# A change to a kernel

A Trainium2 kernel in raw Bass. Each change is traced through the code before it is run; then its result is given, and at the end why.

## The inputs

From the reference program:

~~~python
D_MODEL = 1024
BATCH = 1
SEQ = 256
DEPTH = 2
N_MIXERS = 2
CONV_WIDTH = 3
HEAD_DIM = 64
N_Q_HEADS = D_MODEL // HEAD_DIM
N_KV_HEADS = 4
GROUP = N_Q_HEADS // N_KV_HEADS
WINDOW = 128
BLOCK = 128
D_FF = ((8 * D_MODEL // 3 + 255) // 256) * 256
QKV_WIDTH = (N_Q_HEADS + 2 * N_KV_HEADS) * HEAD_DIM
N_CONV_LAYERS = (DEPTH + 1) // 2
N_ATTN_LAYERS = DEPTH // 2
EPS = 1e-6
DEPTH_2 = 1
N_HEADS = 8
HEAD_DIM_2 = D_MODEL // N_HEADS
ATTN_WIDTH = N_HEADS * HEAD_DIM_2
ROT_DIM = HEAD_DIM_2 // 4
ROPE_THETA = 500000.0
MOBA_BLOCK = 256
MOBA_TOPK = 3
Q_CHUNK = 32
LRU_WIDTH = D_MODEL
LRU_BLOCKS = 4
LRU_BLOCK_WIDTH = LRU_WIDTH // LRU_BLOCKS
CONV_WIDTH_2 = 4
LRU_C = 8.0
D_FF_2 = 4 * D_MODEL
NORM_EPS = 1e-6
MASK_VALUE = -1e30
SPLITS = (ATTN_WIDTH, 2 * ATTN_WIDTH, 3 * ATTN_WIDTH,
          3 * ATTN_WIDTH + LRU_WIDTH, 3 * ATTN_WIDTH + 2 * LRU_WIDTH,
          3 * ATTN_WIDTH + 2 * LRU_WIDTH + D_MODEL)
IN_COLS = 3 * ATTN_WIDTH + 2 * LRU_WIDTH + 2 * D_MODEL
def setup_inputs(seed=0):
    out = dict(first_inputs(seed))
    for name, value in second_inputs(seed + 1).items():
        if name != "x":
            out[name + "_2"] = value
    return out
def setup_inputs(seed=0):
    import zlib
    import numpy as np
    out = dict(_drawn_inputs(seed))
    spreads = {}
    factors = {'attn_q_gain': 5.0,
     'attn_k_gain': 4.958,
     'attn_sinks': 27.234,
     'conv_b_2': 3.382,
     'b_rg_a_2': 58.897,
     'b_rg_i_2': 33.669,
     'mlp_post_norm_2': 2.728}
    for name, (base, spread) in spreads.items():
        noise = np.random.default_rng([zlib.crc32(name.encode()), seed]).standard_normal(out[name].shape)
        drawn = base * np.exp(spread * noise) if base else spread * noise
        out[name] = jnp.asarray(drawn.astype(out[name].dtype))
    for name, factor in factors.items():
        out[name] = (out[name] * factor).astype(out[name].dtype)
    return out
~~~

## The kernel

This version passes the check below. Parts that the changes do not touch are left out, as marked.

~~~python
from contextlib import ExitStack
import concourse.bass as bass
from concourse import mybir
import numpy as np
F32 = mybir.dt.float32
F32R = mybir.dt.float32r
ACT = mybir.ActivationFunctionType
ALU = mybir.AluOpType
AX = mybir.AxisListType
P = 128
TOK = 256
D = 1024
KT = D // P
WARMING = 5
EPS = 1e-6
# ... lines 16 to 22 left out
PIECE = 8 * P
# ... lines 24 to 31 left out
B0, T0 = {}, {}
_b = _t = 0
for _name, _n in BODIES:
    B0[_name], T0[_name] = _b, _t
# ... lines 36 to 57 left out
def vec_columns():
    at, out = 0, {}
# ... lines 60 to 68 left out
PAIRS1 = HEADS1 // 2
# ... lines 70 to 72 left out
def build(nc, bias_in_dram, x_in, stream, vecs_in, sinks_in, cons_in, out):
    with ExitStack() as ctx:
        sb = lambda n, s, d=F32: ctx.enter_context(nc.sbuf_tensor(n, s, d))
        sem = lambda n: ctx.enter_context(nc.semaphore(n))
        raw = sb("raw", [P, 4, 2 * PIECE])
        whi = sb("whi", [P, 4, 8, P], F32R)
        wlo = sb("wlo", [P, 4, 8, P], F32R)
        x = sb("x", [P, KT, TOK])
        xa = sb("xa", [P, KT, 2, TOK], F32R)
        xb = sb("xb", [P, KT, 2, TOK], F32R)
        spill = sb("spill", [P, 4, TOK])
        z = sb("z", [P, 4, TOK])
        act1 = sb("act1", [P, 2, TOK])
        gate = sb("gate", [P, 2, TOK])
        sq = sb("sq", [P, 2, TOK])
        ssum = sb("ssum", [P, TOK])
        lnms = sb("lnms", [P, TOK])
        rbc = sb("rbc", [P, TOK])
# ... lines 91 to 97 stand in the diff
        nlam8 = sb("nlam8", [P, KT])
        rtmp = sb("rtmp", [ROWS, 2, TOK])
        rcos = sb("rcos", [P, TOK])
        rsin = sb("rsin", [ROWS, TOK])
        upsq = sb("upsq", [P, 4, TOK])
        scratch = sb("scratch", [P, 1])
        lntok = sb("lntok", [P, 4])
        rtok = sb("rtok", [P, 4])
# ... lines 106 to 112 stand in the diff
        mt = region.enter_context(nc.sbuf_tensor("mt", [P, 2, D], F32))
        gb = region.enter_context(nc.sbuf_tensor("gb", [P, D], F32))
        diag = region.enter_context(nc.sbuf_tensor("diag", [P, 2, P], F32))
        msum = region.enter_context(nc.sbuf_tensor("msum", [P, 2, 2], F32))
# ... lines 117 to 121 left out
        u = region0.enter_context(nc.sbuf_tensor("u", [P, KT, TOK + 2], F32))
        cv = region0.enter_context(nc.sbuf_tensor("cv", [P, KT, TOK], F32))
        region0.close()
        region1 = ExitStack()
        sb1 = lambda n, s: region1.enter_context(nc.sbuf_tensor(n, s, F32))
        qkv = sb1("qkv", [P, 12, TOK])
# ... lines 128 to 139 stand in the diff
        sb2 = lambda n, s: region2.enter_context(nc.sbuf_tensor(n, s, F32))
        q2 = sb2("q2", [P, HEADS2, TOK])
        k2 = sb2("k2", [P, HEADS2, TOK])
        vtok2 = sb2("vtok2", [P, 2, D])
        xl = sb2("xl", [P, KT, TOK + 3])
        xc = sb2("xc", [P, KT, TOK])
        rr = sb2("rr", [P, KT, TOK])
        g2 = sb2("g2", [P, KT, TOK])
        ga = sb2("ga", [P, KT, TOK])
        gl = sb2("gl", [P, KT, TOK])
        sc2 = sb2("sc2", [P, 2, 3 * P])
        pr2 = sb2("pr2", [P, 2, 3 * P])
        pt2 = sb2("pt2", [P, 2, 3 * P])
        region2.close()
        mix = q2
# ... lines 155 to 160 stand in the diff
        ones_in = sem("ones_in")
        vecs_loaded = sem("vecs_loaded")
        x_loaded = [sem(f"x_loaded{i}") for i in range(4)]
        first_raw = [[sem(f"first_raw{i}_{c}") for c in range(2)] for i in range(1, 4)]
# ... lines 165 to 169 left out
        lo_ready = sem("lo_ready")
        piece_done = sem("piece_done")
# ... lines 172 to 176 left out
        emptied = sem("emptied")
# ... lines 178 to 189 left out
        tap_ready = sem("tap_ready")
        conv_step = sem("conv_step")
        cv_ready = sem("cv_ready")
# ... lines 193 to 199 stand in the diff
        head_ln = sem("head_ln")
        head_inv = sem("head_inv")
        k_ready = sem("k_ready")
        v_turned = sem("v_turned")
        v_ready = sem("v_ready")
# ... lines 205 to 211 stand in the diff
        normed = sem("normed")
        probs = sem("probs")
# ... lines 214 to 220 stand in the diff
        lam_step = sem("lam_step")
        lam_act = sem("lam_act")
        tables_ready = sem("tables_ready")
# ... lines 224 to 308 left out
        def _(sp):
            for i in range(4):
                sp.dma_start(x[:, 2 * i:2 * i + 2, :], x_in[:, 2 * i:2 * i + 2, :]).then_inc(x_loaded[i], 16)
                for c in QUARTERS[i]:
                    at = chunk_offset(c)
                    src = stream[at:at + 2 * P * PIECE].rearrange("(p n) -> p n", p=P)
# ... lines 315 to 317 left out
            def load(b, h, offset, size, waits):
# ... lines 319 to 325 left out
                src = stream[bass.ds(offset, P * size)].rearrange("(p n) -> p n", p=P)
# ... lines 327 to 375 left out
        def _(pe):
            def blocks(slot, X, tiles, dst, first, last, at=0):
                narrow = dst[:, 0:TOK]
                for i0 in range(0, len(tiles), 2):
                    pair = [(i, tiles[i]) for i in range(i0, min(i0 + 2, len(tiles)))]
                    for i, k in pair:
                        if dst.shape[1] == 2 * TOK:
                            pe.matmul(dst, whi[:, slot, at + i, :], X[:, k, :, :], start=first and i == 0, stop=False)
                        else:
                            pe.matmul(narrow, whi[:, slot, at + i, :], X[:, k, 0, :], start=first and i == 0,
                                      stop=False)
                            pe.matmul(narrow, whi[:, slot, at + i, :], X[:, k, 1, :], start=False, stop=False)
                    for i, k in pair:
                        ins = pe.matmul(narrow, wlo[:, slot, at + i, :], X[:, k, 0, :],
                                        start=False, stop=last and i == len(tiles) - 1)
                return ins
            ring = bank[0:4]
            def acc(i, wide=False):
                return ring[i % 4][:, 0:2 * TOK if wide else TOK]
# ... lines 395 to 410 left out
            def unit(slot, X, k0, t, dst, first, last):
                cols = slice(t * P, (t + 1) * P)
# ... lines 413 to 418 left out
            def first_body(name, X, norm, split, split_at, order):
                seen = 0
                for step in order:
                    if step == "norm":
                        if norm is not None:
                            stat(norm)
                        continue
                    a, b, p = step
                    n, tile = 4 * B0[name] + p, T0[name] + p
                    if a == 0:
                        pe.wait_ge(lo_ready, n + 1)
                        if tile >= 4:
                            pe.wait_ge(emptied, tile - 3)
                    for k in range(a, b):
                        if k >= seen:
                            pe.wait_ge(split, split_at + k + 1)
                            seen = k + 1
                        ins = blocks(p, X, [k], acc(p, name in S0), k == 0, k == KT - 1, at=k)
                    if b == KT:
                        ins.then_inc(piece_done, 1)
# ... lines 439 to 470 left out
            def quarters_body():
# ... lines 472 to 474 left out
                for a, b, p in order:
# ... lines 476 to 478 left out
                    else:
                        pe.wait_ge(lo_ready, 2 * c + 2)
                    pe.wait_ge(split_lo, SPLIT["mix0"] + b)
                    ins = blocks(p, xa, range(a, b), acc(p, True), a == 0, b == KT, at=a)
                    if b == KT:
                        ins.then_inc(piece_done, 1)
# ... lines 485 to 487 left out
            pe.wait_ge(small_in, 32)
            def c_tiles():
                for i in range(8):
                    pe.wait_ge(lo_ready, 4 * B0["c"] + i + 1)
                    pe.wait_ge(emptied, T0["c"] + i - 3)
                    blocks(i % 4, xa, range(8), acc(i), True, True).then_inc(piece_done, 1)
# ... lines 494 to 499 left out
            def head_sums(t):
                j = t if t < 2 else t - 2
                pe.wait_ge(head_sq, j + 1)
                if t < 2:
                    pe.matmul(bank[ATT + t][:, 0:TOK], con("half", P), sq[:, t, :],
                              start=True, stop=True).then_inc(head_stat, 1)
                else:
                    pe.wait_ge(head_ln, 2 if t == 4 else t - 2)
                    if t >= 7:
                        pe.wait_ge(pt_ready, t - 6)
                    for tb in range(2):
                        at = HSUM + 2 * tb
                        ins = pe.matmul(bank[ATT][:, at:at + 2], sq[:, t % 2, tb * P:(tb + 1) * P],
                                        con("half", P)[:, 0:P:P // 2], start=True, stop=True)
                    ins.then_inc(head_stat, 1)
            def q_tile(t, half):
                if half == 0:
                    pe.wait_ge(lo_ready, 4 * B0["qkv"] + t + 1)
                    pe.wait_ge(emptied, T0["qkv"] + t - 1)
                ins = blocks(t % 4, xa, range(4 * half, 4 * half + 4), q_bank(t), half == 0, half == 1, at=4 * half)
                if half == 1:
                    ins.then_inc(piece_done, 1)
            first_body("qkv", xa, NORM["mix1"], split_lo, SPLIT["mix1"], STAIR)
            for half in range(2):
                q_tile(4, half)
            head_sums(0)
            head_sums(1)
# ... lines 527 to 538 stand in the diff
                pe.wait_ge(emptied, T0["qkv"] + 4 + i + 1)
                for cols, q_cols, k_cols in ((slice(0, P), slice(0, P), slice(0, P)),
                                             (slice(P, 3 * P), slice(P, 2 * P), slice(0, 2 * P))):
                    for h in range(2):
                        rows = slice(64 * h, 64 * h + 64)
                        ins = pe.matmul(bank[h][:, cols], qkv[rows, 4 + i, q_cols],
# ... lines 545 to 605 stand in the diff
            gated_down("dn1", SPLIT["hid1"])
            def scores2(i):
                h = PAIRS1 + i
                pe.wait_ge(roped, 8 + i + 1)
                if i >= 2:
                    pe.wait_ge(masked, h - 1)
                else:
                    pe.wait_ge(rg_emptied, 16)
                b = bank[ATT + i % 2]
# ... lines 615 to 617 left out
            def turn2(i):
                h = PAIRS1 + i
# ... lines 620 to 628 left out
            def values2(i):
                h = PAIRS1 + i
                pe.wait_ge(pt_ready, h + 1)
                pe.wait_ge(emptied, T0["v2"] + (2 if i < 4 else 4))
                if i >= 1:
                    pe.wait_ge(att_lo, h)
                o = bank[OUT]
                v = [vtok2[:, tb, i * HD2:(i + 1) * HD2] for tb in range(2)]
                pt = pt2[:, i % 2, :]
                pe.matmul(o[:, 0:P], v[0], pt[:, 0:P], start=True, stop=True)
                pe.matmul(o[:, P:2 * P], v[0], pt[:, P:2 * P], start=True, stop=False)
                pe.matmul(o[:, P:2 * P], v[1], pt[:, 2 * P:3 * P], start=False, stop=True).then_inc(att_out, 1)
# ... lines 641 to 648 left out
            for r in range(4, AT["ba"]):
                n = R0 + r
                pe.wait_ge(lo_ready, n + 1)
                if AT["rg"] <= r < AT["v2"]:
# ... lines 653 to 655 left out
                    if part == 0:
                        pe.wait_ge(rbc_ready, NORM["pre2"] + 1)
                        pe.wait_ge(taps, 3 * KT)
# ... lines 659 to 663 left out
                    ins.then_inc(piece_done, 1)
# ... lines 665 to 729 left out
        def _(act):
            def round_weights(b, p, kts=8, free=True):
# ... lines 732 to 736 left out
                src = raw[:, slot, (p % 2) * kts * P:(p % 2 + 1) * kts * P]
# ... lines 738 to 752 left out
            ring = bank[0:4]
# ... lines 754 to 837 left out
            def gated_up(name, norm, layer):
                base = 22 * layer
                def body(i):
                    for p in range(4):
# ... lines 842 to 850 left out
                        else:
                            act.wait_ge(hval_ready, base + 2 * i + p - 1)
                            act.activation(hid[:, 2 * i + p - 2, 0, :], z[:, p, :], ACT.Copy).then_inc(split_hi, 1)
                body(0)
                repeat(act, 10, lambda i: body(i + 1))
            def gated_down(name, gain, norm):
                act.preload_act_table_set(LOGS)
                for q in range(24):
# ... lines 859 to 865 left out
                    if c == 2:
                        act.wait_ge(emptied, T0[name] + 4 * g + 2 + m + 1)
# ... lines 868 to 871 left out
            def head_square(t):
                j = t if t < 2 else t - 2
                act.wait_ge(emptied, T0["qkv"] + t + 1)
                if j >= 2:
                    act.wait_ge(head_stat, j - 1)
                else:
                    act.wait_ge(sq_added, SQ0[NORM["mix1"] + 1])
                act.activation(sq[:, t % 2, :], qkv[:, t, :], ACT.Square).then_inc(head_sq, 1)
            def head_rstd(i):
                cols = slice(4 * i, 4 * i + 4)
                act.wait_ge(head_stat, 3 + i)
                act.activation(lnq[:, cols], bank[ATT][:, HSUM:HSUM + 4], ACT.Ln, scale=1.0 / HD1,
                               bias=EPS).then_inc(head_ln, 1)
                act.wait_ge(head_ln, 3 + i)
                act.activation(rq[:, cols], lnq[:, cols], ACT.Exp, scale=-0.5).then_inc(head_inv, 1)
            for t in range(6):
# ... lines 888 to 891 left out
                next_weights(4 * B0["qkv"] + t)
                if t not in (2, 3):
                    head_square(t)
                if t == 4:
                    for j in range(2):
                        act.wait_ge(head_stat, j + 1)
                        act.activation(lnk[:, j, :], bank[ATT + j][:, 0:TOK], ACT.Ln, scale=1.0 / HD1, bias=EPS)\
# ... lines 899 to 918 stand in the diff
                    act.wait_ge(att_out, i)
                for h in range(2):
                    ins = act.activation(pt1[:, h, :], bank[ATT + h][:, 0:3 * P], ACT.Copy)
# ... lines 922 to 945 stand in the diff
                act.wait_ge(negmax, h + 1)
                if i >= 2:
                    act.wait_ge(pt_turned, h - 1)
                act.activation(pr[:, s, 0:P], sc[:, s, 0:P], ACT.Exp, bias=nmx[:, s, 0:1],
                               accum_out=den[:, s, 0:1])
                act.activation(pr[:, s, P:3 * P], sc[:, s, P:3 * P], ACT.Exp, bias=nmx[:, s, 1:2],
                               accum_out=den[:, s, 1:2]).then_inc(exped, 1)
            def copy_turned(i, pt):
                h = PAIRS1 + i
# ... lines 955 to 957 left out
                act.activation(pt[:, i % 2, :], bank[STAT][:, 0:3 * P], ACT.Copy).then_inc(pt_ready, 1)
# ... lines 959 to 961 left out
            def beside(r):
                if 0 <= r - CONV_AT < 16:
                    t = (r - CONV_AT) // 2
                    if r % 2 == 0:
                        act.wait_ge(emptied, T0["x2"] + t + 1)
# ... lines 967 to 969 left out
                        act.activation(conv_acc(t), xl[:, t, 0:TOK], ACT.Identity, scale=vec("conv2", t),
                                       bias=vec("convb2", t)).then_inc(tap0, 1)
                    if r % 2 == 0 and t >= 1:
                        act.wait_ge(taps, 3 * t)
                        act.activation(xb[:, t - 1, 0, :], xc[:, t - 1, :], ACT.Copy).then_inc(xc_hi, 1)
                if r == CONV_AT + 16:
                    act.wait_ge(taps, 24)
                    act.activation(xb[:, 7, 0, :], xc[:, 7, :], ACT.Copy).then_inc(xc_hi, 1)
                for first, at in ((0, AT["q2"] + 1), (8, AT["k2"] + 1)):
                    if 0 <= r - at < 8:
                        j = first + r - at
                        src, t = ring[j % 4], j % 8
                        act.wait_ge(emptied, T0["q2" if j < 8 else "k2"] + t + 1)
# ... lines 983 to 986 left out
                        act.activation(rtmp[32:48, j % 2, :], src[0:16, 0:TOK], ACT.Copy).then_inc(rot_out, 1)
                if 0 <= r - AT["v2"] < 16:
                    t, odd = divmod(r - AT["v2"], 2)
                    if not odd:
# ... lines 991 to 996 left out
                        act.activation(rr[:, t, :], rr[:, t, :], ACT.Exp, scale=nlam8[:, t:t + 1]).then_inc(a_ready, 1)
# ... lines 998 to 1000 left out
                if r - AT["v2"] in (16, 17):
                    half = slice(0, 6) if r == AT["v2"] + 16 else slice(6, KT)
                    act.wait_ge(m_step, 6 if r == AT["v2"] + 16 else KT)
# ... lines 1004 to 1020 left out
            for r in range(AT["ba"]):
                n = R0 + r
                if AT["rg"] <= r < AT["v2"]:
# ... lines 1024 to 1026 left out
                    for m in range(4):
                        t = 4 * (part % 2) + m
                        act.activation((rr if part < 2 else ga)[:, t, :], rg_acc(part, m), ACT.Sigmoid,
                                       bias=vec("ba" if part < 2 else "bi", t)).then_inc(rg_emptied, 1)
# ... lines 1031 to 1142 left out
        def _(dve):
            def rest_weights(b, p, kts=8, free=True):
# ... lines 1145 to 1148 left out
                src = raw[:, slot, (p % 2) * kts * P:(p % 2 + 1) * kts * P]
# ... lines 1150 to 1165 left out
            ring = bank[0:4]
            def acc(i):
                return ring[i % 4][:, 0:TOK]
# ... lines 1169 to 1184 left out
            dve.memset(pt1[:], 0.0).then_inc(warm_ready, 1)
# ... lines 1186 to 1189 left out
            def first_rest(i, c):
# ... lines 1191 to 1198 left out
                else:
                    ins.then_inc(lo_ready, 2)
# ... lines 1201 to 1212 left out
            def decay_constant(q):
# ... lines 1214 to 1219 left out
                if q == 2:
                    dve.wait_ge(lam_act, 1)
                    dve.tensor_scalar(L[2], L[1], 1.0, None, ALU.add).then_inc(lam_step, 1)
                    dve.wait_ge(lam_step, 3)
                    dve.tensor_scalar(L[4], L[2], -1.0, 1e-30, ALU.add, ALU.max).then_inc(lam_step, 1)
                    dve.wait_ge(lam_step, 4)
                    dve.reciprocal(L[0], L[4]).then_inc(lam_step, 1)
                if q == 4:
# ... lines 1228 to 1231 left out
                    dve.scalar_tensor_tensor(out=L[4], in0=L[2], scalar=1.0, in1=L[4], op0=ALU.is_equal,
                                             op1=ALU.add).then_inc(lam_step, 1)
                    dve.wait_ge(lam_step, 7)
                    dve.tensor_tensor(L[4], L[4], L[1], ALU.mult).then_inc(lam_step, 1)
                    dve.wait_ge(lam_step, 8)
                    dve.scalar_tensor_tensor(out=L[3], in0=L[5], scalar=0.0, in1=L[4], op0=ALU.max,
                                             op1=ALU.add).then_inc(lam_step, 1)
# ... lines 1239 to 1247 stand in the diff
                sum_tile(S0["bx"] + 4 * i + p, p, z[:, p, :])
                if i == 0 and p < 2:
                    rest_weights(B0["bx"] + i + 1, p)
                    if p == 1:
                        rms(0)
                        scale_sum(T0["bx"], SCALED["bx"], 0)
                        scale_sum(T0["bx"] + 1, SCALED["bx"], 1)
                else:
                    scale_sum(T0["bx"] + 4 * i + p, SCALED["bx"], p)
                    rest_weights(B0["bx"] + i + 1, p)
            def conv_taps(t0):
                for tap in (1, 2):
                    for t in (t0, t0 + 1):
# ... lines 1261 to 1264 left out
                        dve.scalar_tensor_tensor(out=cv[:, t, :], in0=u[:, t, tap:TOK + tap],
                                                 scalar=vec("conv", 8 * tap + t), in1=cv[:, t, :],
                                                 op0=ALU.mult, op1=ALU.add).then_inc(conv_step, 1)
# ... lines 1268 to 1272 left out
            def split_lo_z(t):
                dve.wait_ge(split_hi, SPLIT["cy"] + t + 1)
                dve.tensor_tensor(xb[:, t, 1, :], z[:, t % 4, :], xb[:, t, 0, :].bitcast(F32), ALU.subtract)\
                   .then_inc(split_lo, 1)
            for t in range(8):
# ... lines 1278 to 1280 left out
                dve.wait_ge(piece_done, 4 * B0["c"] + t + 1)
                dve.tensor_tensor(z[:, t % 4, :], acc(t), cv[:, t, :], ALU.mult).then_inc(emptied, 1)
                next_weights(4 * B0["c"] + t)
                split_lo_z(t)
                if t == 1:
# ... lines 1286 to 1292 stand in the diff
                    next_weights(4 * B0[name] + t)
                    norm_lo(t, gain, split_at)
            def gated_up(name, norm, layer):
                base = 22 * layer
                split_at = SPLIT["hid0"] if layer == 0 else SPLIT["hid1"]
                def body(i):
                    for p in range(4):
                        tile = T0[name] + 4 * i + p
# ... lines 1301 to 1307 left out
                        else:
                            dve.wait_ge(emptied, tile + 1)
# ... lines 1310 to 1337 left out
            def scale_head(t):
                dve.wait_ge(piece_done, 4 * B0["qkv"] + t + 1)
                dve.tensor_tensor(qkv[:, t, :], q_bank(t), rbc[:], ALU.mult).then_inc(emptied, 1)
            rms(NORM["mix1"])
            for t in range(5):
                scale_head(t)
                next_weights(4 * B0["qkv"] + t)
            for j in range(2):
                dve.wait_ge(head_inv, j + 1)
                dve.wait_ge(kgain_ready, 1)
                dve.scalar_tensor_tensor(out=qkv[:, j, :], in0=qkv[:, j, :], scalar=kgain[:], in1=kinv[:, j, :],
# ... lines 1349 to 1355 stand in the diff
                dve.wait_ge(head_inv, 3 + i)
                for b in range(2):
# ... lines 1358 to 1391 stand in the diff
            gated_down("dn1", "pre2", SPLIT["pre2"])
            dve.memset(rtmp[:], 0.0)
            dve.memset(xl[:, :, 0:3], 0.0).then_inc(pad2_ready, 1)
            def mask2(i):
                s, h = i % 2, PAIRS1 + i
                dve.wait_ge(scores, h + 1)
                if i >= 2:
                    dve.wait_ge(exped, h - 1)
                dve.scalar_tensor_tensor(out=sc2[:, s, :], in0=bank[ATT + s][:, 0:3 * P], scalar=HD2 ** -0.5,
                                         in1=con("mask", 3 * P), op0=ALU.mult, op1=ALU.add).then_inc(masked, 1)
                dve.wait_ge(masked, h + 1)
                dve.tensor_reduce(mx[:, s, 0:1], sc2[:, s, 0:P], AX.X, ALU.max)
                dve.tensor_reduce(mx[:, s, 1:2], sc2[:, s, P:3 * P], AX.X, ALU.max).then_inc(maxed, 1)
                dve.wait_ge(maxed, h + 1)
                dve.tensor_scalar(nmx[:, s, :], mx[:, s, :], -1.0, None, ALU.mult).then_inc(negmax, 1)
            def normalise2(i):
# ... lines 1408 to 1414 stand in the diff
            def xc_split(t):
                dve.wait_ge(xc_hi, t + 1)
                dve.tensor_tensor(xb[:, t, 1, :], xc[:, t, :], xb[:, t, 0, :].bitcast(F32), ALU.subtract)\
                   .then_inc(xc_lo, 1)
            def beside(r):
                if 0 <= r - CONV_AT < 17:
# ... lines 1421 to 1423 left out
                    for j in ((2, 3) if odd else (1,)):
                        if t == KT:
# ... lines 1426 to 1430 left out
                        dve.scalar_tensor_tensor(out=xc[:, t, :] if j == 3 else conv_acc(t),
                                                 in0=xl[:, t, j:j + TOK], scalar=vec("conv2", 8 * j + t),
                                                 in1=conv_acc(t), op0=ALU.mult, op1=ALU.add).then_inc(taps, 1)
                if 0 <= r - AT["v2"] - 2 < 16 and (r - AT["v2"]) % 2 == 0:
                    t = (r - AT["v2"] - 2) // 2
                    dve.wait_ge(a2_ready, t + 1)
                    dve.scalar_tensor_tensor(out=xl[:, t, 0:TOK], in0=sq[:, t % 2, :], scalar=1.0,
                                             in1=gate[:, t % 2, :], op0=ALU.add, op1=ALU.mult).then_inc(m_step, 1)
# ... lines 1439 to 1448 left out
                if head_of(r - 5) is not None:
                    i = head_of(r - 5)
                    dve.wait_ge(att_hi, PAIRS1 + i + 1)
                    dve.tensor_tensor(xb[:, i, 1, :], bank[OUT][:, 0:TOK], xb[:, i, 0, :].bitcast(F32),
                                      ALU.subtract).then_inc(att_lo, 1)
            for r in range(AT["ba"]):
# ... lines 1455 to 1458 left out
                elif name == "v2":
                    j, p = divmod(r - AT["v2"], 4)
                    if p == 3:
                        dve.wait_ge(piece_done, n + 1)
                        dve.wait_ge(rtok_ready, 1)
                        for t in range(2):
                            dve.tensor_scalar(vtok2[:, t, 512 * j:512 * (j + 1)], ring[2 * j + t][:, :],
                                              rtok[:, 2 * t:2 * t + 1], None, ALU.mult).then_inc(emptied, 1)
# ... lines 1467 to 1560 left out
            for t in range(2):
                gained_half(1, t)
                dve.wait_ge(minv_ready, t + 1)
                dve.tensor_scalar(diag[:, t, :], con("ident", P), minv[:, t:t + 1], None, ALU.mult)\
                   .then_inc(diag_ready, 1)
                if t == 0:
                    for half in range(2):
                        tiles = slice(4 * half, 4 * half + 4)
                        dve.wait_ge(turned_out, half + 1)
                        dve.tensor_tensor(x[:, tiles, 0:P], bank[half][:, :].rearrange("p (a b) -> p a b", a=4),
                                          x[:, tiles, 0:P], ALU.add).then_inc(final, 1)
# ... lines 1572 to 1575 left out
        def _(pool):
            def add_square(t, norm):
                if 1 <= t < (7 if norm in LATE else 8):
                    pool.wait_ge(squared, 8 * norm + t + 1)
                    if t == 1:
                        if norm > 0:
                            pool.wait_ge(stat_ready, norm)
                        pool.tensor_tensor(ssum[:], sq[:, 0, :], sq[:, 1, :], ALU.add).then_inc(sq_added, 1)
                    else:
                        pool.wait_ge(sq_added, SQ0[norm] + t - 1)
                        pool.tensor_tensor(ssum[:], ssum[:], sq[:, t % 2, :], ALU.add).then_inc(sq_added, 1)
# ... lines 1587 to 1589 left out
            def down(name, norm):
                for t in range(KT):
                    if t % 2 == 0:
                        for s in (t, t + 1):
                            pool.wait_ge(emptied, T0[name] + 2 * t + s - t + 1)
                            pool.tensor_tensor(x[:, s, :], x[:, s, :], z[:, s - t, :], ALU.add).then_inc(pre_added, 1)
# ... lines 1596 to 1621 left out
                    scaled_conv(2 * i - 4)
            scaled_conv(4)
            scaled_conv(6)
# ... lines 1625 to 1647 stand in the diff
            def rope(j):
                src, t = (q2, j) if j < 8 else (k2, j - 8)
                rows = src[0:ROWS, t, :]
# ... lines 1651 to 1653 left out
                pool.tensor_tensor(rows, rows, rtmp[:, j % 2, :], ALU.add).then_inc(roped, 1)
            pool.wait_ge(rbc_ready, NORM["pre2"] + 1)
            pool.tensor_copy(rcos[:], rbc[:]).then_inc(tables_ready, 1)
            pool.tensor_tensor(rsin[:], con("sin", TOK, ROWS), rbc[0:ROWS, :], ALU.mult)
            pool.wait_ge(tables_ready, 1)
            pool.tensor_tensor(rcos[0:ROWS, :], rcos[0:ROWS, :], con("cos", TOK, ROWS), ALU.mult)\
# ... lines 1660 to 1662 left out
            pool.wait_ge(xc_lo, KT)
# ... lines 1664 to 1676 left out
            for t in range(KT):
                pool.wait_ge(emptied, T0["bl"] + t + 1)
                pool.tensor_tensor(z[:, t % 4, :], z[:, t % 4, :], ga[:, t, :], ALU.add).then_inc(merged, 1)
            add_squares(NORM["post2"])
            add_squares(NORM["mpre"])
            def up_lo(i):
                for p in range(4):
                    pool.wait_ge(upsq_ready, 4 * i + p + 1)
                    pool.wait_ge(split_hi, SPLIT["hid2"] + 4 * i + p + 1)
                    pool.tensor_tensor(hid[:, 4 * i + p, 1, :], upsq[:, p, :], hid[:, 4 * i + p, 0, :].bitcast(F32),
                                       ALU.subtract).then_inc(split_lo, 1)
# ... lines 1688 to 1693 left out
def _stream(w):
    out = []
    def columns(m, cols, rows=slice(0, D)):
        out.append(_chunk(m, rows, cols))
    def cols(start):
# ... lines 1699 to 1717 left out
    qkv = w["attn_w_qkv"][0]
# ... lines 1719 to 1721 left out
    wo = w["attn_w_o"][0][order]
# ... lines 1723 to 1767 left out
    before = np.where(k > q, q + P - k, BIG)
# ... lines 1769 to 1804 left out
~~~

## The check

Each version is built for the chip and then run in the instruction-level simulator with its race detector on. The run must end, and the outputs must be finite and agree with the reference within bounds. A version can fail by a data race, a semaphore race, a deadlock, NaN or inf, wrong values, a read of memory that it has not written, or a refusal by the build. The simulator fills memory that was never written with NaN and refuses most reads of bytes that still belong to an earlier tile.

## Change 1, to the kernel above

~~~diff
--- before.py
+++ after.py
@@ -91,7 +91,6 @@
         vecs = sb("vecs", [P, NVEC])
         cons = sb("cons", [P, NCON])
         sinks = sb("sinks", [P, 4 * PAIRS1])
-        nsinks = sb("nsinks", [P, 4 * PAIRS1])
         kgain = sb("kgain", [P, 1])
         lamb = sb("lamb", [P, 6, KT])
         lam8 = sb("lam8", [P, KT])
@@ -106,7 +105,6 @@
         mx = sb("mx", [P, 2, 4])
         nmx = sb("nmx", [P, 2, 4])
         den = sb("den", [P, 2, 4])
-        esink = sb("esink", [P, 2, 4])
         rden = sb("rden", [P, 2, 4])
         region = ExitStack()
         hid = region.enter_context(nc.sbuf_tensor("hid", [P, 32, 2, TOK], F32R))
@@ -128,12 +126,12 @@
         lnk = sb1("lnk", [P, 2, TOK])
         kinv = sb1("kinv", [P, 2, TOK])
         vtok = sb1("vtok", [P, 2, TOK])
-        sc1 = sb1("sc1", [P, 2, 2, 3 * P])
-        pr1 = sb1("pr1", [P, 2, 2, 3 * P])
+        sc1 = sb1("sc1", [P, 2, 2, 3 * P + 2])
+        pr1 = sb1("pr1", [P, 2, 2, 3 * P + 2])
         pt1 = sb1("pt1", [P, 2, 3 * P])
         lnq = sb1("lnq", [P, 32])
         rq = sb1("rq", [P, 32])
-        sb1("unused1", [P, 22 * 2 * TOK - (12 + 2 + 2 + 2) * TOK - 2 * 2 * 2 * 384 - 2 * 384 - 64])
+        sb1("unused1", [P, 22 * 2 * TOK - (12 + 2 + 2 + 2) * TOK - 2 * 2 * 2 * 386 - 2 * 384 - 64])
         bias = sb1("bias", [P, HEADS1, 3 * P])
         region1.close()
         region2 = ExitStack()
@@ -155,6 +153,9 @@
         bank = [ctx.enter_context(nc.psum_tensor(f"bank{i}", [P, 512], F32)) for i in range(8)]
         STAT, ATT, OUT = 4, 5, 7
         HSUM = 3 * P
+        SPAN1 = (slice(0, P + 1), slice(P + 1, 3 * P + 2))
+        KEYS1 = (slice(0, P), slice(P + 1, 3 * P + 1))
+        SINK1 = slice(P, 3 * P + 2, 2 * P + 1)
         con = lambda name, n, rows=P: cons[0:rows, CON[name]:CON[name] + n]
         vec = lambda name, i: vecs[:, VEC[name] + i:VEC[name] + i + 1]
         small_in = sem("small_in")
@@ -193,7 +194,7 @@
         silu_ready = sem("silu_ready")
         gate_ready = sem("gate_ready")
         kgain_ready = sem("kgain_ready")
-        nsinks_ready = sem("nsinks_ready")
+        sink_ready = sem("sink_ready")
         bias_in = sem("bias_in")
         head_sq = sem("head_sq")
         head_stat = sem("head_stat")
@@ -205,7 +206,6 @@
         scores = sem("scores")
         masked = sem("masked")
         maxed = sem("maxed")
-        nmx_ready = sem("nmx_ready")
         negmax = sem("negmax")
         exped = sem("exped")
         den_step = sem("den_step")
@@ -214,7 +214,7 @@
         pt_turned = sem("pt_turned")
         pt_ready = sem("pt_ready")
         att_out = sem("att_out")
-        att_copied = sem("att_copied")
+        normed_last = sem("normed_last")
         att_hi = sem("att_hi")
         att_lo = sem("att_lo")
         pad2_ready = sem("pad2_ready")
@@ -527,12 +527,13 @@
             for half in range(2):
                 q_tile(5, half)
             head_sums(4)
-            pe.wait_ge(emptied, T0["qkv"] + 4)
-            for f in range(2):
-                for tb in range(2):
-                    ins = pe.transpose(bank[OUT][:, (2 * tb + f) * P:(2 * tb + f + 1) * P],
-                                       qkv[:, 2 + f, tb * P:(tb + 1) * P], con("ident", P))
-            ins.then_inc(v_turned, 1)
+            def turn_values():
+                pe.wait_ge(emptied, T0["qkv"] + 4)
+                for f in range(2):
+                    for tb in range(2):
+                        ins = pe.transpose(bank[OUT][:, (2 * tb + f) * P:(2 * tb + f + 1) * P],
+                                           qkv[:, 2 + f, tb * P:(tb + 1) * P], con("ident", P))
+                ins.then_inc(v_turned, 1)
             def scores1(i):
                 if i >= 1:
                     pe.wait_ge(masked, i)
@@ -545,61 +546,88 @@
                                         qkv[rows, i // 4, k_cols], start=True, stop=True)
                 ins.then_inc(scores, 1)
             def turn1(i):
-                pe.wait_ge(normed, i + 1)
+                if i < PAIRS1 - 1:
+                    pe.wait_ge(normed, i + 1)
+                else:
+                    pe.wait_ge(normed_last, 1)
                 if i >= 1:
                     pe.wait_ge(pt_ready, i)
+                if i == 6:
+                    pe.wait_ge(head_ln, 2 + PAIRS1)
                 for h in range(2):
                     for j in range(3):
-                        ins = pe.transpose(bank[ATT + h][:, j * P:(j + 1) * P], pr1[:, i % 2, h, j * P:(j + 1) * P],
+                        at = j * P + min(j, 1)
+                        ins = pe.transpose(bank[ATT + h][:, j * P:(j + 1) * P], pr1[:, i % 2, h, at:at + P],
                                            con("ident", P))
                 ins.then_inc(pt_turned, 1)
             def values1(i):
                 pe.wait_ge(pt_ready, i + 1)
                 if i == 0:
                     pe.wait_ge(v_ready, 1)
-                if i >= 2:
-                    pe.wait_ge(att_copied, i - 1)
-                for h in range(2):
-                    o = bank[STAT if i % 2 == 0 else OUT][64 * h:64 * h + 64, :]
-                    g = 2 * (i // 4) + h
-                    v = [vtok[:, tb, g * 64:g * 64 + 64] for tb in range(2)]
-                    pt = pt1[:, h, :]
-                    pe.matmul(o[:, 0:P], v[0], pt[:, 0:P], start=True, stop=True)
-                    pe.matmul(o[:, P:2 * P], v[0], pt[:, P:2 * P], start=True, stop=False)
-                    ins = pe.matmul(o[:, P:2 * P], v[1], pt[:, 2 * P:3 * P], start=False, stop=True)
+                if i >= 1:
+                    pe.wait_ge(att_lo, i)
+                for j, (cols, tb) in enumerate(((slice(0, P), 0), (slice(P, 2 * P), 0), (slice(P, 2 * P), 1))):
+                    for h in range(2):
+                        g = 2 * (i // 4) + h
+                        ins = pe.matmul(bank[STAT][64 * h:64 * h + 64, cols], vtok[:, tb, g * 64:g * 64 + 64],
+                                        pt1[:, h, j * P:(j + 1) * P], start=tb == 0, stop=j != 1)
                 ins.then_inc(att_out, 1)
+            WO_FIRST = (bank[2], bank[3], bank[OUT], bank[1])
+            def wo_blocks(a, b, *pieces):
+                for p in pieces:
+                    if a == 0:
+                        pe.wait_ge(lo_ready, 4 * B0["wo"] + p + 1)
+                        if p < 2:
+                            pe.wait_ge(emptied, T0["qkv"] + 11 + p)
+                        elif p == 2:
+                            pe.wait_ge(v_ready, 1)
+                        else:
+                            pe.wait_ge(masked, PAIRS1)
+                    pe.wait_ge(att_lo, b)
+                    ins = blocks(p, xb, range(a, b), WO_FIRST[p][:, 0:TOK], a == 0, b == KT, at=a)
+                    if b == KT:
+                        ins.then_inc(piece_done, 1)
             pe.wait_ge(k_ready, 2)
-            for s in range(PAIRS1 + 1):
-                if s < PAIRS1:
-                    scores1(s)
-                if s < 6:
-                    q_tile(s + 6, 0)
-                if s == 6:
-                    ring = bank[2:4] + bank[0:2]
-                    pe.wait_ge(emptied, T0["qkv"] + 11)
-                    first_body("wo", xb, None, att_lo, 0, [(0, 4, 0)])
-                if s == 7:
-                    first_body("wo", xb, None, att_lo, 0, [(4, 5, 0), (4, 5, 1)])
-                if s == 8:
-                    pe.wait_ge(masked, PAIRS1)
-                    first_body("wo", xb, None, att_lo, 0, [(0, 6, 2), (0, 1, 3)])
-                if s < 7:
-                    head_sums(s + 5)
-                if s >= 1:
-                    turn1(s - 1)
-                if s < 6:
-                    q_tile(s + 6, 1)
-                if s == 6:
-                    pe.wait_ge(emptied, T0["qkv"] + 12)
-                    first_body("wo", xb, None, att_lo, 0, [(0, 4, 1)])
-                if s == 7:
-                    first_body("wo", xb, None, att_lo, 0, [(5, 6, 0), (5, 6, 1)])
-                if s == 8:
-                    first_body("wo", xb, None, att_lo, 0, [(1, 4, 3)])
-                if s >= 1:
-                    values1(s - 1)
-            first_body("wo", xb, None, att_lo, 0, [(6, 7, 0), (6, 7, 1), (6, 7, 2), (4, 5, 3)]
-                       + [(7, 8, 0), (7, 8, 1), (7, 8, 2), (5, 8, 3)])
+            scores1(0)
+            turn_values()
+            q_tile(6, 0)
+            head_sums(5)
+            q_tile(6, 1)
+            scores1(1)
+            q_tile(7, 0)
+            q_tile(7, 1)
+            head_sums(6)
+            for s in range(5):
+                turn1(s)
+                if s < 4:
+                    q_tile(s + 8, 0)
+                else:
+                    wo_blocks(0, 4, 0)
+                values1(s)
+                scores1(s + 2)
+                if s < 4:
+                    q_tile(s + 8, 1)
+                else:
+                    wo_blocks(0, 4, 1)
+                head_sums(s + 7)
+            turn1(5)
+            wo_blocks(4, 5, 0, 1)
+            wo_blocks(0, 1, 2)
+            values1(5)
+            scores1(7)
+            wo_blocks(1, 5, 2)
+            turn1(6)
+            wo_blocks(0, 3, 3)
+            values1(6)
+            wo_blocks(3, 5, 3)
+            wo_blocks(5, 6, 0, 1, 2)
+            turn1(7)
+            wo_blocks(5, 6, 3)
+            wo_blocks(6, 7, 0, 1)
+            values1(7)
+            wo_blocks(6, 7, 2, 3)
+            wo_blocks(7, 8, 0, 1, 2, 3)
+            ring = bank[2:4] + bank[0:2]
             rest("wo", xb)
             first_body("up1", xa, NORM["ffn1"], split_lo, SPLIT["ffn1"], STAIR)
             rest("up1", xa)
@@ -899,20 +927,17 @@
                            .then_inc(head_ln, 1)
                         act.wait_ge(head_ln, j + 1)
                         act.activation(kinv[:, j, :], lnk[:, j, :], ACT.Exp, scale=-0.5).then_inc(head_inv, 1)
-            act.wait_ge(v_turned, 1)
-            act.activation(vtok[:].rearrange("p a b -> p (a b)"), bank[OUT][:, :], ACT.Copy).then_inc(v_ready, 1)
             def exps1(i):
                 s = i % 2
                 if i >= 2:
                     act.wait_ge(pt_turned, i - 1)
                 act.wait_ge(negmax, i + 1)
                 for b in range(2):
-                    cols = slice(0, P) if b == 0 else slice(P, 3 * P)
                     for h in range(2):
                         j = 2 * b + h
-                        act.activation(pr1[:, s, h, cols], sc1[:, s, h, cols], ACT.Exp, bias=nmx[:, s, j:j + 1],
-                                       accum_out=den[:, s, j:j + 1])
-                act.activation(esink[:, s, :], mx[:, s, :], ACT.Exp).then_inc(exped, 1)
+                        ins = act.activation(pr1[:, s, h, SPAN1[b]], sc1[:, s, h, SPAN1[b]], ACT.Exp,
+                                             bias=nmx[:, s, j:j + 1], accum_out=den[:, s, j:j + 1])
+                ins.then_inc(exped, 1)
             def copy_turned1(i):
                 act.wait_ge(pt_turned, i + 1)
                 if i >= 1:
@@ -922,24 +947,24 @@
                 ins.then_inc(pt_ready, 1)
             def copy_out1(i):
                 act.wait_ge(att_out, i + 1)
-                if i >= 2:
-                    act.wait_ge(att_lo, i - 1)
-                act.activation(z[:, i % 2, :], bank[STAT if i % 2 == 0 else OUT][:, 0:TOK], ACT.Copy)\
-                   .then_inc(att_copied, 1)
-                act.wait_ge(att_copied, i + 1)
-                act.activation(xb[:, i, 0, :], z[:, i % 2, :], ACT.Copy).then_inc(att_hi, 1)
-            for s in range(PAIRS1 + 2):
-                if s >= 2:
-                    copy_out1(s - 2)
-                if 1 <= s <= PAIRS1:
+                act.activation(xb[:, i, 0, :], bank[STAT][:, 0:TOK], ACT.Copy).then_inc(att_hi, 1)
+            def copy_values():
+                act.wait_ge(v_turned, 1)
+                act.activation(vtok[:].rearrange("p a b -> p (a b)"), bank[OUT][:, :], ACT.Copy).then_inc(v_ready, 1)
+            for s in range(PAIRS1 + 1):
+                if s >= 1:
                     copy_turned1(s - 1)
+                if s < PAIRS1:
+                    exps1(s)
                 if s < 7:
                     head_rstd(s + 1)
-                if s < PAIRS1:
-                    exps1(s)
                 if s < 6:
+                    head_square(s + 6)
                     next_weights(4 * B0["qkv"] + s + 6)
-                    head_square(s + 6)
+                if s == 0:
+                    copy_values()
+                if s >= 1:
+                    copy_out1(s - 1)
             ring = bank[2:4] + bank[0:2]
             def exps(i, sc, pr):
                 h, s = PAIRS1 + i, i % 2
@@ -1239,9 +1264,6 @@
                     dve.wait_ge(lam_step, 9)
                     dve.tensor_scalar(lam8[:], L[3], 8.0, None, ALU.mult)
                     dve.tensor_scalar(nlam8[:], L[3], -8.0, None, ALU.mult).then_inc(lam_step, 1)
-                if q == 5:
-                    dve.wait_ge(small_in, 32)
-                    dve.tensor_scalar(nsinks[:], sinks[:], -1.0, None, ALU.mult).then_inc(nsinks_ready, 1)
             def bx_step(i, p):
                 if i >= 1:
                     dve.wait_ge(u_ready, 2 * i)
@@ -1286,7 +1308,8 @@
                     conv_taps(6)
             def add_residual(n, t, tile):
                 dve.wait_ge(piece_done, n + 1)
-                dve.tensor_tensor(x[:, t, :], acc(tile), x[:, t, :], ALU.add).then_inc(emptied, 1)
+                src = bank[OUT][:, 0:TOK] if n == 4 * B0["wo"] + 2 else acc(tile)
+                dve.tensor_tensor(x[:, t, :], src, x[:, t, :], ALU.add).then_inc(emptied, 1)
             def residual_part(name, gain, split_at):
                 for t in range(8):
                     add_residual(4 * B0[name] + t, t, T0[name] + t)
@@ -1349,7 +1372,6 @@
                                          op0=ALU.mult, op1=ALU.mult).then_inc(k_ready, 1)
             scale_head(5)
             dve.wait_ge(bias_in, 16)
-            dve.wait_ge(nsinks_ready, 1)
             def mask1(i):
                 s = i % 2
                 dve.wait_ge(scores, i + 1)
@@ -1358,34 +1380,42 @@
                     cols = slice(0, P) if b == 0 else slice(P, 3 * P)
                     for h in range(2):
                         j = 4 * i + 2 * b + h
-                        ins = dve.scalar_tensor_tensor(out=sc1[:, s, h, cols], in0=bank[h][:, cols],
+                        ins = dve.scalar_tensor_tensor(out=sc1[:, s, h, KEYS1[b]], in0=bank[h][:, cols],
                                                        scalar=rq[:, j:j + 1], in1=bias[:, 2 * i + h, cols],
                                                        op0=ALU.mult, op1=ALU.add)
                 ins.then_inc(masked, 1)
                 dve.wait_ge(masked, i + 1)
-                dve.tensor_reduce(mx[:, s, 0:2], sc1[:, s, :, 0:P], AX.X, ALU.max)
-                dve.tensor_reduce(mx[:, s, 2:4], sc1[:, s, :, P:3 * P], AX.X, ALU.max).then_inc(maxed, 1)
-                dve.wait_ge(maxed, i + 1)
-                dve.scalar_tensor_tensor(out=nmx[:, s, :], in0=mx[:, s, :], scalar=-1.0,
-                                         in1=nsinks[:, 4 * i:4 * i + 4], op0=ALU.mult, op1=ALU.min)\
-                   .then_inc(nmx_ready, 1)
-                dve.wait_ge(nmx_ready, i + 1)
-                dve.tensor_tensor(mx[:, s, :], nmx[:, s, :], sinks[:, 4 * i:4 * i + 4], ALU.add).then_inc(negmax, 1)
+                dve.wait_ge(sink_ready, i + 1)
+                dve.tensor_reduce(nmx[:, s, 0:2], sc1[:, s, :, SPAN1[0]], AX.X, ALU.max, negate=True)
+                dve.tensor_reduce(nmx[:, s, 2:4], sc1[:, s, :, SPAN1[1]], AX.X, ALU.max, negate=True)\
+                   .then_inc(negmax, 1)
             def denominators(i):
-                s = i % 2
                 dve.wait_ge(exped, i + 1)
-                dve.tensor_tensor(den[:, s, :], den[:, s, :], esink[:, s, :], ALU.add).then_inc(den_step, 1)
-                dve.wait_ge(den_step, 2 * i + 1)
-                dve.reciprocal(rden[:, s, :], den[:, s, :]).then_inc(den_step, 1)
+                dve.reciprocal(rden[:, i % 2, :], den[:, i % 2, :]).then_inc(den_step, 1)
+            def out_lo(i):
+                dve.wait_ge(att_hi, i + 1)
+                dve.tensor_tensor(xb[:, i, 1, :], bank[STAT][:, 0:TOK], xb[:, i, 0, :].bitcast(F32), ALU.subtract)\
+                   .then_inc(att_lo, 1)
             for s in range(PAIRS1):
                 if s >= 1:
                     denominators(s - 1)
                 mask1(s)
+                if s >= 2:
+                    out_lo(s - 2)
+                if s < 6:
+                    scale_head(s + 6)
                 if s < 7:
                     next_weights(4 * B0["qkv"] + s + 5)
-                if s < 6:
-                    scale_head(s + 6)
             denominators(PAIRS1 - 1)
+            dve.wait_ge(den_step, PAIRS1)
+            for b in range(2):
+                for h in range(2):
+                    j, s = 2 * b + h, (PAIRS1 - 1) % 2
+                    ins = dve.tensor_scalar(pr1[:, s, h, KEYS1[b]], pr1[:, s, h, KEYS1[b]], rden[:, s, j:j + 1], None,
+                                            ALU.mult)
+            ins.then_inc(normed_last, 1)
+            out_lo(PAIRS1 - 2)
+            out_lo(PAIRS1 - 1)
             ring = bank[2:4] + bank[0:2]
             residual_part("wo", "ffn1", SPLIT["ffn1"])
             gated_up("up1", NORM["ffn1"], 1)
@@ -1408,7 +1438,7 @@
                 s, h = i % 2, PAIRS1 + i
                 dve.wait_ge(exped, h + 1)
                 dve.reciprocal(rden[:, s, :], den[:, s, :]).then_inc(den_step, 1)
-                dve.wait_ge(den_step, 2 * PAIRS1 + i + 1)
+                dve.wait_ge(den_step, PAIRS1 + i + 1)
                 dve.tensor_scalar(pr2[:, s, 0:P], pr2[:, s, 0:P], rden[:, s, 0:1], None, ALU.mult)
                 dve.tensor_scalar(pr2[:, s, P:3 * P], pr2[:, s, P:3 * P], rden[:, s, 1:2], None, ALU.mult)\
                    .then_inc(probs, 1)
@@ -1625,23 +1655,25 @@
             add_squares(NORM["ffn0"])
             gates("up0", NORM["ffn0"], 0)
             down("dn0", NORM["mix1"])
-            def attention_lo(i):
-                pool.wait_ge(att_hi, i + 1)
-                pool.tensor_tensor(xb[:, i, 1, :], z[:, i % 2, :], xb[:, i, 0, :].bitcast(F32), ALU.subtract)\
-                    .then_inc(att_lo, 1)
-            for i in range(PAIRS1 + 1):
-                if i < PAIRS1:
-                    s = i % 2
-                    pool.wait_ge(exped, i + 1)
-                    pool.wait_ge(den_step, 2 * i + 2)
-                    for b in range(2):
-                        cols, n = (slice(0, P), P) if b == 0 else (slice(P, 3 * P), 2 * P)
-                        ins = pool.tensor_tensor(pr1[:, s, :, cols], pr1[:, s, :, cols],
-                                                 rden[:, s, 2 * b:2 * b + 2].unsqueeze(2).to_broadcast([P, 2, n]),
-                                                 ALU.mult)
-                    ins.then_inc(normed, 1)
-                if i >= 1:
-                    attention_lo(i - 1)
+            def place_sinks(i):
+                pool.tensor_copy(sc1[:, i % 2, :, SINK1],
+                                 sinks[:, 4 * i:4 * i + 4].rearrange("p (b h) -> p h b", b=2)).then_inc(sink_ready, 1)
+            pool.wait_ge(small_in, 32)
+            pool.wait_ge(piece_done, 4 * B0["qkv"])
+            place_sinks(0)
+            place_sinks(1)
+            for i in range(PAIRS1 - 1):
+                s = i % 2
+                pool.wait_ge(exped, i + 1)
+                if i + 2 < PAIRS1:
+                    place_sinks(i + 2)
+                pool.wait_ge(den_step, i + 1)
+                for b in range(2):
+                    n = (b + 1) * P
+                    ins = pool.tensor_tensor(pr1[:, s, :, KEYS1[b]], pr1[:, s, :, KEYS1[b]],
+                                             rden[:, s, 2 * b:2 * b + 2].unsqueeze(2).to_broadcast([P, 2, n]),
+                                             ALU.mult)
+                ins.then_inc(normed, 1)
             add_squares(NORM["ffn1"])
             gates("up1", NORM["ffn1"], 1)
             down("dn1", NORM["pre2"])
~~~

### Trace

1. Hunks in order.
 - `nsinks` and `esink` are removed. `sc1`, `pr1` go from 384 to 386 columns, and `unused1` shrinks to match.
 - `SPAN1`, `KEYS1`, `SINK1` are new. `nsinks_ready`, `nmx_ready`, `att_copied` go; `sink_ready`, `normed_last` arrive.
 - PE: `turn_values` is deferred, `turn1` reads with an offset, `values1` uses only `bank[STAT]`, `wo_blocks` uses banks 2, 3, 7, 1, and the schedule is unrolled.
 - ACT: one Exp covers each span, `copy_out1` reads PSUM, `copy_values` moves, the loop is reordered.
 - DVE: negated reduces, `out_lo`, a last normalisation, `add_residual` reads `bank[OUT]` for piece 2, `den_step` is recounted.
 - Pool: `place_sinks`, seven normalisations.

2. Layout. Columns 0..127 hold keys of block 0, 128 its sink, 129..384 keys of block 1, 385 its sink. `SINK1 = slice(128, 386, 257)` gives 128 and 385. `SPAN1` is 0..128 and 129..385. `turn1` takes `at` = 0, 129, 257, the three key blocks. Sinks `4*i + 2*b + h` rearranged "(b h) -> h b" give [P,2,2], matching `sc1[:, s, :, SINK1]`. `unused1` = 11264 − 4608 − 3088 − 768 − 64 = 2736 columns, and both 386-wide buffers total 3088, so `bias` keeps its offset. `lnq` and `rq` shift by 16 columns inside the region.

3. Does `place_sinks(0)` overwrite region bytes still in use? The region overlays `hid` and the conv buffers. Pool waits `piece_done >= 4*B0["qkv"]`, so every earlier matmul, dn0 included, has ended reading `hid`. Pool's own `down("dn0", ...)` precedes it. `hid` writers were read by those matmuls. `cv` and `u` were consumed before. This closes.

4. `place_sinks(i+2)` rewrites columns 128 and 385 of slot i%2 after `exped >= i+1`, when Exp of pair i has read `sc1`. Does the reduce of pair i also end first? Exp waited on `negmax >= i+1`, so it did. `mask1(i+2)` writes only key columns, and the reduce waits `sink_ready >= i+3`. `sink_ready` reaches 8 through 2 + 6. Before mask1(i+2) rewrites keys, the DVE has run `denominators(i+1)`, which waits `exped >= i+2`. Closed.

5. Two negated reduces write `nmx[:, s, 0:2]` and `[2:4]`; the increment is on the second. VectorE is a strict FIFO whose operations complete in turn, and the passing code used the same pair form on `mx`; the Trainium skill (VectorE page) says a following operation starts after the pipe empties. The minimum of −max with the sink included equals the old `nmx`. `negate=True` is a keyword no printed line used before; it is a natural reduce option, and the printed lines cannot show it refused. Exp over span gives a den that includes exp(sink − max). Finite.

6. `nmx` slot reuse: reduce of i+2 follows `denominators(i+1)`, hence Exp of i. `den` slot: Exp i+2 waits `pt_turned >= i+1`, hence `normed >= i+1`, hence the reciprocal of i. `rden` slot: reciprocal i+2 waits `exped >= i+3`, whose Exp waited `pt_turned >= i+1`, after Pool read `rden` of i. For pair 7, DVE waits `den_step >= 8`; slot 1 was last read by pair 5. `den_step` has one increment a pair, so 8, and `normalise2` waits 8 + i + 1. Does any left-out reader count `normed` or `den_step`? The printed users agree.

7. `pr1` key columns normalised by Pool while sink columns are untouched and never read by PE. For pair 7, DVE alone writes after `exped >= 8`.

8. PSUM map: banks 0 and 1 scores, 2 and 3 q tiles (`q_bank` left out), 4 STAT, 5 and 6 ATT turns, 7 OUT. `turn_values` writes bank 7 after `scores1(0)`; `copy_values` waits `v_turned`. HSUM columns 384..391 of bank 5 sit beside the turns. `head_sums(t)` for t≥7 waits `pt_ready >= t−6`: head_sums(7) follows turn1(0) and waits `pt_ready >= 1`. ACT must have finished copying bank 5: yes. `head_rstd` reads bank 5 on ACT while turn1 writes it on PE: is turn1(i) ordered after `head_rstd`? head_sums(5) precedes turn1(0) and rstd(1) reads it. On ACT iteration 0: exps1(0), head_rstd(1), head_square(6). PE head_sums(6) waits `head_sq` for 6, issued after rstd(1) and also waits `head_ln >= 4`. `head_sums(6)` precedes turn1(0); rstd(2), its reader, comes in ACT iteration 1 after copy_turned1(0), exps1(1).

9. So turn1(0) writes bank 5 after head_sums(6) wrote it, with rstd(2) pending on ACT. In ACT order rstd(2) follows copy_turned1(0), which waits `pt_turned >= 1`. So turn1(0) completes before rstd(2) starts. head_sums(7) then waits `head_ln >= 5`. `head_ln`: two for k, then rstd(i) makes it 3+i, so rstd(2) gives 5. Good. turn1(1) comes after head_sums(7), which needs rstd(2); rstd(3) follows copy_turned1(1). Pattern holds to head_sums(11) at s=4, waiting `head_ln >= 9` (rstd 6). Then turn1(5); ACT iteration 6: copy_turned1(5), exps1(6), rstd(7) reads bank 5. turn1(6) waits `head_ln >= 10`, which is rstd(7). That closes the collision the explicit `if i == 6` line names.

10. Could turn's `start=True` clear or the data of HSUM be lost? Transposes write columns 0..383 only; bits, not data, are cleared. Fine.

11. Deadlock walk. ACT s=0: exps1(0) needs mask1(0), which needs scores1(0) and rq from rstd(0). Where is rstd(0)? Its call is in left-out lines near t loop, as `head_ln` requires 3 first. head_square(6) waits `emptied` of scale_head(6); DVE does mask1(0), then scale_head(6). q_tile(6) on PE precedes. scale_head(6) needs q_tile(6,1), after head_sums(5), whose head_square(5) is in the t loop and whose `head_ln >= 3` is rstd(0). Good. copy_values needs turn_values. scores1(1) waits `masked >= 1` and `emptied` of tile 5+... `T0+4+1+1` = six tiles, met. head_sums(6) waits ACT square 6. ACT next_weights(6) after; turn1(0) needs `normed 1`: Pool needs den_step 1 from denominators(0), in DVE s=1, after next_weights(5) of s=0. q_tile(7) needs `emptied >= T0+6`, scale 5. Good.

12. Middle trip s=1..: scores1(s+2) waits masked s+2. PE order turn1(s), q_tile(s+8,0), values1(s), scores1(s+2). q_tile(8,0) waits `emptied` T0+7 (scale 6) and lo_ready of tile 8: DVE next_weights(s+5) for 4 ahead; tile 8's weights follow tile 4. values1(1) waits `att_lo 1`: out_lo(0) is in DVE s=2 after mask1(2). mask1(2) needs scores1(2), issued at PE s=0 after values1(0), and rq of rstd(2), ACT iteration 1, before copy_out1(0). denominators(1) needs exped 2: ACT iteration 1. out_lo(0) needs att_hi 1 from copy_out1(0), ACT end of iteration 1, after head_square(7), which needs scale_head(7) in DVE s=1. No cycle.

13. head_square(7) also waits `head_stat >= j−1` = 4, that is head_sums(5). head_square(8) in iteration 2 needs scale_head(8), in DVE s=2 after out_lo(0). q_tile(8,1) at PE s=0 end. Fine. ACT iteration 2 begins copy_turned1(1), waiting `att_out 1`, present; turn1(1) needs normed 2. exps1(2) needs negmax 3. Good.

14. End: `wo_blocks(0,4,0)` waits `att_lo >= 4` at s=4 between turn1(4) and values1(4), where values1(4) needs `att_lo 4` anyway. out_lo(3) is DVE s=5 after mask1(5), needing scores1(5), issued at PE s=3. copy_out1(3) is ACT iteration 4 end, after exps1(4) and square(10). scale_head(10) at DVE s=4. Good. `emptied >= T0+11` is scale 10: DVE s=4. `wo_blocks(0,4,1)` needs scale 11 at DVE s=5, q_tile(11,1) being PE s=3. lo_ready of wo weights come from next_weights(s+5) for tiles 8 and up. For the wo piece 0, slot follows tile 8; `next_weights(8)` at DVE s=3. Piece 3 follows tile 11, at s=6, needing no wo matmul. `wo_blocks(4,5)` waits att_lo 5: out_lo(4) at DVE s=6 after mask1(6), needing scores1(6), PE s=4. `wo_blocks(5,6)` waits att_lo 6: out_lo(5), s=7 after scores1(7). Fine. Piece 3 waits masked 8, bank 1 free.

15. piece_done order: pieces 0, 1, 2, 3 finish last in order. `rest` after reads `ring` = banks 2, 3, 0, 1 under emptied counts; piece 2's bank 7 is drained by DVE in `add_residual`. acc(3) must be bank 1 for T0["wo"]+3: ring (2,3,0,1) index 3 is bank 1 provided T0["wo"]%4 = 0, as the old `first_body` used with acc(p). Good. Tile 6 on bank 0 waits emptied; bank 0 is idle.

16. `values1` accumulation: column 128..255 starts with j=1 for both h, on quadrants 0-1 and 2-3. j=0 start then j=1 start clears bits of the bank quadrant, with j=0 complete. `stop=j != 1` is right. Bank 4 readers: ACT copy then DVE subtract after att_hi; PE waits att_lo. `out_lo`'s PSUM read and F32R output mirror `att_lo` of the second layer's printed form. First use of bank 4 against earlier STAT readers: bank 4 was read for mix1's rbc before scale_head, so `k_ready` covers it.

17. `z` is no longer used; Pool reads of bank none. `pt1` reuse: copy_turned1 waits att_out i. Its zero memset stays.

18. Forecast: no step found a fault. The riskiest access is `turn1(6)` into bank 5 beside rstd(7), closed by `pe.wait_ge(head_ln, 2 + PAIRS1)`. Residual doubt lies in left-out lines and `negate=True`.

Verdict before the run: it passes the check (chance of passing: 77 in 100).

### Result

The version deadlocked.

~~~text
DeadlockException: Deadlock detected!
simulate(): machine quiescent with 12 timeline(s) still parked — deadlock:
  Core 0: DVE waits for an instruction of its own.
  The program has branches, so an instruction said to be still to come may never run.
  Core 0: DVE is stuck at I-9558 (TensorScalarPtr, kernel.py:1436): maxed (Sem157) is 1 and must be >= 9. DVE I-9587 (TensorReduce, kernel.py:1434) would add 1, but comes 18 instructions after this wait, on the same engine; 6 more instructions would add to it.
  Core 0: PE is stuck at I-4196 (EventSemaphore, just before kernel.py:654): probs (Sem162) is 0 and must be >= 1. DVE I-9575 (TensorScalarPtr, kernel.py:1443) would add 1, but comes 11 instructions after I-9558, where DVE is stuck; 7 more instructions would add to it.
  Core 0: ACT is stuck at I-7460 (Activation, kernel.py:974): negmax (Sem158) is 8 and must be >= 9. DVE I-9558 (TensorScalarPtr, kernel.py:1436) would add 1, but DVE is stuck at it; 7 more instructions would add to it.
  Core 0: SP is 
~~~

## Trying a fix

DVE is stuck in `mask2`: `maxed` is 1 and must be >= 9. The wait is `dve.wait_ge(maxed, h + 1)` with `h = PAIRS1 + i`, so for i = 0 it asks for 8 + 0 + 1 = 9. It counted eight increments from `mask1`, one a pair. The change made `mask1` reduce straight into `nmx` and deleted its `maxed` increment, so only the reduce of `mask2(0)` has added 1. ACT at `negmax` >= 9 and PE at `probs` >= 1 wait behind DVE; the SP line is cut. The wait has to count layer 2 alone: i + 1. Restoring increments in `mask1` would serve only this offset. `masked`, `negmax`, `exped`, `att_hi` and `att_lo` still gain one a pair, and `den_step` was already recounted in `normalise2`, so their printed waits stand.

~~~diff
--- before.py
+++ after.py
@@ -1433,5 +1433,5 @@
                 dve.tensor_reduce(mx[:, s, 0:1], sc2[:, s, 0:P], AX.X, ALU.max)
                 dve.tensor_reduce(mx[:, s, 1:2], sc2[:, s, P:3 * P], AX.X, ALU.max).then_inc(maxed, 1)
-                dve.wait_ge(maxed, h + 1)
+                dve.wait_ge(maxed, i + 1)
                 dve.tensor_scalar(nmx[:, s, :], mx[:, s, :], -1.0, None, ALU.mult).then_inc(negmax, 1)
             def normalise2(i):
~~~

After the reduce of `mask2(i)`, `maxed` is i + 1, exactly what the new wait asks, and it still orders both reduces before the negation reads `mx`. The eight `mask2` calls give eight increments, matching the message's count of 1 + 1 + 6. No storage changes. The run already passed layer 1 without a reported race, so the remaining risk is a later fault the deadlock hid, or wrong values, which are compared only at the end. Chance of passing: 91 in 100.

The patched version read memory that it had not written, or went out of bounds.

~~~text
RuntimeError: Attempt to read data for sbuf tensor mx (id: 34) accessed memory that's partially uninitialized
~~~

### A second try, on top of the first

The first fault is gone: `mask2` now gets past its `maxed` wait, and a second fault that it hid shows. The message says that a read of `mx` touched bytes never written. `mx` is [P, 2, 4]. `mask2` writes columns 0 and 1 of slot s, then negates `mx[:, s, :]`, all four. Before the change `mask1` wrote all four columns of both slots, so columns 2 and 3 held old but written values. The change moved its reduces into `nmx`, and no printed line writes those columns now. `exps` takes only `nmx[:, s, 0:1]` and `nmx[:, s, 1:2]` as bias, so the negation needs two columns; filling the others would compute unused values. `normalise2` also reads four columns, of `den`, but `exps1` still writes all of them in both slots.

~~~diff
--- before.py
+++ after.py
@@ -1434,5 +1434,5 @@
                 dve.tensor_reduce(mx[:, s, 1:2], sc2[:, s, P:3 * P], AX.X, ALU.max).then_inc(maxed, 1)
                 dve.wait_ge(maxed, i + 1)
-                dve.tensor_scalar(nmx[:, s, :], mx[:, s, :], -1.0, None, ALU.mult).then_inc(negmax, 1)
+                dve.tensor_scalar(nmx[:, s, 0:2], mx[:, s, 0:2], -1.0, None, ALU.mult).then_inc(negmax, 1)
             def normalise2(i):
                 s, h = i % 2, PAIRS1 + i
~~~

The negation now reads exactly the two columns that the reduces of the same `mask2` call wrote, after the `maxed` wait, and writes the two that `exps` reads. No count or space total moves. `den` and `rden` stay fully written by layer 1. What remains is a third leftover of layer 1 in lines left out, or wrong values, since the outputs have not yet been compared; both look unlikely. Chance of passing: 91 in 100.

The patched version passed the check.

The run confirms that the counts are met, that the bytes read are written and that the outputs agree; it was not made on a chip. The two patches together cure both faults: no order is added, and no overlap or part of the change is given up. The same narrowing to `0:2` could be made in `normalise2`, whose reciprocal takes four columns of `den` and `rden` where the two multiplies after it use two.

## Why change 1 failed

Two rules decide the case. The first comes from the code and the first message: a wait passes only when enough increments arrive, and an engine cannot reach increments behind its own wait. Before the change the eight increments of `mask1` made the count of `mask2` reachable: the reduce of `mask2(0)` then brought `maxed` to 9. A chip would hang too, since every remaining instruction that raises the count lies behind the wait (not run).

The second comes from the check's terms: each byte that a VectorE instruction reads has to be written first, used later or not. `mask1`'s reduces had met it. The printed `exps` takes only columns 0 and 1 of `nmx`, so what was computed from the unwritten columns would not have served as its bias; the fault is the read itself.

The trace in hindsight. Steps 1 and 5 left out the deciding fact, and step 18 was wrong. Step 1 lists `nsinks_ready`, `nmx_ready` and `att_copied` as going, but not that `mask1` stops incrementing `maxed`, whose declaration stays in the diff's context lines. Step 5 noted only "the increment is on the second" and never asked who else counts `maxed`. Step 6 checked the recount of `den_step` to `PAIRS1 + i + 1`, and the same test on `maxed` was not made. Nor did any step ask who still reads `mx` in full once `mask1` no longer writes it; step 6 followed the slots of `nmx`, `den` and `rden`, not those of `mx`.

Step 5 also left `negate=True` as a doubt; the build accepted it, and the patched version, which uses it in `mask1`, gave outputs that agree. Step 3 was closed without the left-out readers of the region, but the passing run does not contradict it. The deadlock walk in steps 11 to 14 stopped at the first attention layer, before `mask2`. Step 18 therefore found no fault and put the doubt in the left-out lines and `negate=True`, while both faults stood in printed lines. Step 8 gives the HSUM columns as 384..391, but `head_sums` writes, and `head_rstd` reads, only four, 384..387; step 10's conclusion is not affected. Step 17's "`z` is no longer used" holds only for the attention output: the printed `down` still adds `z[:, s - t, :]`. Step 5's account of the pipe omits the exception on the VectorE page of the Trainium skill, that a following operation which is not held starts earlier; neither fault turned on it.

To carry over. When a change removes an increment from a loop, search every remaining `wait_ge` on that semaphore, later phases with a cumulative offset such as `PAIRS1 + i + 1` included, and recount the total against each threshold. When it removes writes to a buffer, check that each remaining read covers only bytes that something still writes before it.
